# RWKV phase: ordering of the interleaved side projections on the tensor engine against the readers of the shared PSUM banks

A Trainium2 kernel in raw Bass, reviewed for correctness before it was run.

## The reference

~~~python
import math
import jax
import jax.numpy as jnp
from jax import lax
import numpy as np
D_MODEL = 1024
BATCH = 1
SEQ = 256
DEPTH = 2
RMS_EPS = 1e-6
CONV_WIDTH = 4
N_BRANCH = 3
LRU_WIDTH = 1024
LRU_BLOCKS = 16
LRU_BLOCK_DIM = LRU_WIDTH // LRU_BLOCKS
LRU_C = 8.0
GDN_HEADS = 8
GDN_DK = 128
GDN_DV = 128
GDN_QK_WIDTH = GDN_HEADS * GDN_DK
GDN_V_WIDTH = GDN_HEADS * GDN_DV
GDN_CHUNK = 64
RWKV_HEADS = 16
RWKV_HD = 64
RWKV_WIDTH = RWKV_HEADS * RWKV_HD
RWKV_DECAY_RANK = 64
RWKV_ICLR_RANK = 64
RWKV_GATE_RANK = 128
RWKV_GN_EPS = 64e-5
RWKV_SIZES = (RWKV_WIDTH, RWKV_WIDTH, RWKV_WIDTH, RWKV_DECAY_RANK, RWKV_ICLR_RANK, RWKV_GATE_RANK)
RWKV_IN_WIDTH = sum(RWKV_SIZES)
RWKV_OFFSETS = tuple(sum(RWKV_SIZES[:i + 1]) for i in range(len(RWKV_SIZES) - 1))
IN_SIZES = (LRU_WIDTH, LRU_WIDTH, 2 * GDN_QK_WIDTH + GDN_V_WIDTH, GDN_V_WIDTH, GDN_HEADS, GDN_HEADS, RWKV_IN_WIDTH, N_BRANCH * D_MODEL)
IN_WIDTH = sum(IN_SIZES)
IN_OFFSETS = tuple(sum(IN_SIZES[:i + 1]) for i in range(len(IN_SIZES) - 1))
PEER_HEADS = 8
PEER_NKEYS = 128
PEER_EXPERTS = PEER_NKEYS * PEER_NKEYS
PEER_DKEY = 256
PEER_HALF = PEER_DKEY // 2
PEER_TOPK = 16
PEER_BLOCK = 128
kernel_name = 'hybrid_rglru_gdn_rwkv7_peer_trunk'
def rmsnorm(x, w):
    xf = x.astype(jnp.float32)
    y = xf * lax.rsqrt(jnp.mean(xf * xf, axis=-1, keepdims=True) + RMS_EPS)
    return (y * w.astype(jnp.float32)).astype(x.dtype)
def l2norm(x):
    return x * lax.rsqrt(jnp.sum(x * x, axis=-1, keepdims=True) + RMS_EPS)
def causal_depthwise_conv(x, w):
    taps, seq = w.shape[0], x.shape[1]
    xp = jnp.pad(x, ((0, 0), (taps - 1, 0), (0, 0)))
    return sum(xp[:, j:j + seq] * w[j] for j in range(taps))
def token_shift(z, mu):
    z_prev = jnp.pad(z, ((0, 0), (1, 0), (0, 0)))[:, :-1]
    return z + mu * (z_prev - z)
def rglru_branch(u, gate, conv_w, conv_b, w_a, b_a, w_x, b_x, lam):
    bsz, seq, _ = u.shape
    f32 = jnp.float32
    xc = causal_depthwise_conv(u, conv_w) + conv_b
    xh = xc.reshape(bsz, seq, LRU_BLOCKS, LRU_BLOCK_DIM)
    r = jax.nn.sigmoid(jnp.einsum('btni,nij->btnj', xh, w_a).reshape(bsz, seq, LRU_WIDTH) + b_a)
    i = jax.nn.sigmoid(jnp.einsum('btni,nij->btnj', xh, w_x).reshape(bsz, seq, LRU_WIDTH) + b_x)
    log_a = (-LRU_C * r.astype(f32)) * jax.nn.softplus(-lam.astype(f32))
    a = jnp.exp(log_a)
    b = jnp.sqrt(-jnp.expm1(2.0 * log_a)) * (i * xc).astype(f32)
    def combine(left, right):
        a_l, b_l = left
        a_r, b_r = right
        return a_l * a_r, a_r * b_l + b_r
    _, h = lax.associative_scan(combine, (a, b), axis=1)
    return h.astype(u.dtype) * jax.nn.gelu(gate)
def chunked_gated_delta_rule(q, k, v, beta, g):
    bsz, seq, heads, dk = q.shape
    dv = v.shape[-1]
    c = GDN_CHUNK
    n = seq // c
    def to_chunks(t):
        t = t.reshape((bsz, n, c, heads) + t.shape[3:])
        return jnp.moveaxis(t, 3, 1)
    q, k, v, beta, g = (to_chunks(t) for t in (q, k, v, beta, g))
    g = jnp.cumsum(g, axis=-1)
    incl = jnp.tril(jnp.ones((c, c), dtype=bool))
    strict = jnp.tril(jnp.ones((c, c), dtype=bool), -1)
    decay = jnp.exp(jnp.where(incl, g[..., :, None] - g[..., None, :], -jnp.inf))
    k_beta = k * beta[..., None]
    a_mat = jnp.where(strict, jnp.einsum('bhnik,bhnjk->bhnij', k_beta, k) * decay, 0.0)
    lower = a_mat + jnp.eye(c, dtype=a_mat.dtype)
    rhs = jnp.concatenate([v * beta[..., None], k_beta * jnp.exp(g)[..., None]], axis=-1)
    sol = lax.linalg.triangular_solve(lower, rhs, left_side=True, lower=True, unit_diagonal=True)
    u_c, w_c = sol[..., :dv], sol[..., dv:]
    qk = jnp.einsum('bhnik,bhnjk->bhnij', q, k) * decay
    q_dec = q * jnp.exp(g)[..., None]
    k_dec = k * jnp.exp(g[..., -1:] - g)[..., None]
    g_tot = jnp.exp(g[..., -1])
    def step(state, inp):
        qk_n, qd_n, kd_n, u_n, w_n, gt_n = inp
        v_new = u_n - jnp.einsum('bhck,bhkv->bhcv', w_n, state)
        o = jnp.einsum('bhck,bhkv->bhcv', qd_n, state) + jnp.einsum('bhcs,bhsv->bhcv', qk_n, v_new)
        state = state * gt_n[..., None, None] + jnp.einsum('bhck,bhcv->bhkv', kd_n, v_new)
        return state, o
    xs = tuple(jnp.moveaxis(t, 2, 0) for t in (qk, q_dec, k_dec, u_c, w_c, g_tot))
    s0 = jnp.zeros((bsz, heads, dk, dv), q.dtype)
    _, o = lax.scan(step, s0, xs)
    return jnp.transpose(o, (1, 0, 3, 2, 4)).reshape(bsz, seq, heads, dv)
def gdn_branch(qkv, z, alpha, beta_pre, conv_w, a_log, dt_bias, norm_w):
    bsz, seq, _ = qkv.shape
    f32 = jnp.float32
    qkv = jax.nn.silu(causal_depthwise_conv(qkv, conv_w)).astype(f32)
    q, k, v = jnp.split(qkv, (GDN_QK_WIDTH, 2 * GDN_QK_WIDTH), axis=-1)
    q = l2norm(q.reshape(bsz, seq, GDN_HEADS, GDN_DK)) * (GDN_DK ** -0.5)
    k = l2norm(k.reshape(bsz, seq, GDN_HEADS, GDN_DK))
    v = v.reshape(bsz, seq, GDN_HEADS, GDN_DV)
    beta = jax.nn.sigmoid(beta_pre.astype(f32))
    g = -jnp.exp(a_log.astype(f32)) * jax.nn.softplus(alpha.astype(f32) + dt_bias.astype(f32))
    o = chunked_gated_delta_rule(q, k, v, beta, g)
    o = o * lax.rsqrt(jnp.mean(o * o, axis=-1, keepdims=True) + RMS_EPS) * norm_w.astype(f32)
    o = o * jax.nn.silu(z.astype(f32).reshape(bsz, seq, GDN_HEADS, GDN_DV))
    return o.reshape(bsz, seq, GDN_V_WIDTH).astype(z.dtype)
def rwkv7_branch(z_rw, mu, w0, w_up, a0, a_up, g_up, k_k, k_a, r_k, lnx_w, lnx_b):
    bsz, seq, _ = z_rw.shape
    f32 = jnp.float32
    zs = token_shift(z_rw, mu)
    r, k, v, wl, al, gl = jnp.split(zs, RWKV_OFFSETS, axis=-1)
    w_log = -jax.nn.softplus(-(w0 + jnp.tanh(wl) @ w_up)) - 0.5
    decay = jnp.exp(-jnp.exp(w_log.astype(f32)))
    a = jax.nn.sigmoid(a0 + al @ a_up)
    gate = jax.nn.sigmoid(gl) @ g_up
    heads = lambda t: t.astype(f32).reshape(bsz, seq, RWKV_HEADS, RWKV_HD)
    kk = l2norm(heads(k * k_k))
    k = k * (1.0 + (a - 1.0) * k_a)
    r_h, k_h, v_h, a_h, w_h = heads(r), heads(k), heads(v), heads(a), heads(decay)
    def step(state, inp):
        r_t, w_t, k_t, v_t, kk_t, kka_t = inp
        s_kk = jnp.einsum('bhvk,bhk->bhv', state, kk_t)
        state = state * w_t[:, :, None, :] - s_kk[..., None] * kka_t[:, :, None, :] + v_t[..., None] * k_t[:, :, None, :]
        return state, jnp.einsum('bhvk,bhk->bhv', state, r_t)
    xs = tuple(jnp.swapaxes(t, 0, 1) for t in (r_h, w_h, k_h, v_h, kk, kk * a_h))
    s0 = jnp.zeros((bsz, RWKV_HEADS, RWKV_HD, RWKV_HD), f32)
    _, o = lax.scan(step, s0, xs)
    o = jnp.swapaxes(o, 0, 1)
    mean = jnp.mean(o, axis=-1, keepdims=True)
    var = jnp.mean(jnp.square(o - mean), axis=-1, keepdims=True)
    o = ((o - mean) * lax.rsqrt(var + RWKV_GN_EPS)).reshape(bsz, seq, RWKV_WIDTH)
    o = o * lnx_w.astype(f32) + lnx_b.astype(f32)
    bonus = jnp.sum(r_h * k_h * r_k.astype(f32), axis=-1, keepdims=True) * v_h
    o = (o + bonus.reshape(bsz, seq, RWKV_WIDTH)) * gate.astype(f32)
    return o.astype(z_rw.dtype)
def hybrid_mixer(xn, w_in, lru_conv_w, lru_conv_b, lru_w_a, lru_b_a, lru_w_x, lru_b_x, lru_lambda,
                 gdn_conv_w, gdn_a_log, gdn_dt_bias, gdn_norm_w,
                 rwkv_mu, rwkv_w0, rwkv_w_up, rwkv_a0, rwkv_a_up, rwkv_g_up, rwkv_k_k, rwkv_k_a,
                 rwkv_r_k, rwkv_lnx_w, rwkv_lnx_b, merge_b, p_lru, p_gdn, p_rwkv, w_out):
    z = xn @ w_in
    u_lru, g_lru, qkv, z_gdn, alpha, beta_pre, z_rw, z_merge = jnp.split(z, IN_OFFSETS, axis=-1)
    y_a = rglru_branch(u_lru, g_lru, lru_conv_w, lru_conv_b, lru_w_a, lru_b_a, lru_w_x, lru_b_x, lru_lambda)
    y_b = gdn_branch(qkv, z_gdn, alpha, beta_pre, gdn_conv_w, gdn_a_log, gdn_dt_bias, gdn_norm_w)
    y_c = rwkv7_branch(z_rw, rwkv_mu, rwkv_w0, rwkv_w_up, rwkv_a0, rwkv_a_up, rwkv_g_up, rwkv_k_k,
                       rwkv_k_a, rwkv_r_k, rwkv_lnx_w, rwkv_lnx_b)
    g_a, g_b, g_c = jnp.split(jax.nn.sigmoid(z_merge + merge_b), N_BRANCH, axis=-1)
    merged = g_a * (y_a @ p_lru) + g_b * (y_b @ p_gdn) + g_c * (y_c @ p_rwkv)
    return merged @ w_out
def peer_ffn(xn, w_query, sub_keys, expert_u, expert_v):
    bsz, seq, dim = xn.shape
    q = (xn @ w_query).reshape(bsz, seq, PEER_HEADS, 2, PEER_HALF)
    s = jnp.einsum('bthsc,hsnc->bthsn', q, sub_keys).astype(jnp.float32)
    top_s, top_i = lax.top_k(s, PEER_TOPK)
    cand_s = (top_s[..., 0, :, None] + top_s[..., 1, None, :]).reshape(bsz, seq, PEER_HEADS, PEER_TOPK * PEER_TOPK)
    cand_i = (top_i[..., 0, :, None] * PEER_NKEYS + top_i[..., 1, None, :]).reshape(bsz, seq, PEER_HEADS, PEER_TOPK * PEER_TOPK)
    best_s, best_pos = lax.top_k(cand_s, PEER_TOPK)
    expert_idx = jnp.take_along_axis(cand_i, best_pos, axis=-1)
    gate = jax.nn.softmax(best_s, axis=-1)
    n_blocks = (bsz * seq) // PEER_BLOCK
    x_blk = xn.reshape(n_blocks, PEER_BLOCK, dim)
    i_blk = expert_idx.reshape(n_blocks, PEER_BLOCK, PEER_HEADS * PEER_TOPK)
    g_blk = gate.reshape(n_blocks, PEER_BLOCK, PEER_HEADS * PEER_TOPK)
    def block(args):
        xb, ib, gb = args
        u = jnp.take(expert_u, ib, axis=0)
        act = gb.astype(xb.dtype) * jax.nn.gelu(jnp.einsum('pkd,pd->pk', u, xb))
        vv = jnp.take(expert_v, ib, axis=0)
        return jnp.einsum('pk,pkd->pd', act, vv)
    y = lax.map(block, (x_blk, i_blk, g_blk))
    return y.reshape(bsz, seq, dim)
def setup_inputs(seed: int = 0) -> dict:
    key = jax.random.key(seed)
    ks = iter(jax.random.split(key, 48))
    f32 = jnp.float32
    L = DEPTH
    def normal(shape, scale):
        return scale * jax.random.normal(next(ks), shape, f32)
    def uniform(shape, lo, hi):
        return jax.random.uniform(next(ks), shape, f32, lo, hi)
    x = normal((BATCH, SEQ, D_MODEL), 1.0)
    norm_mix_w = 1.0 + normal((L, D_MODEL), 0.02)
    norm_ffn_w = 1.0 + normal((L, D_MODEL), 0.02)
    final_norm_w = 1.0 + normal((D_MODEL,), 0.02)
    w_in = normal((L, D_MODEL, IN_WIDTH), D_MODEL ** -0.5)
    lru_conv_w = normal((L, CONV_WIDTH, LRU_WIDTH), CONV_WIDTH ** -0.5)
    lru_conv_b = normal((L, LRU_WIDTH), 0.02)
    lru_w_a = normal((L, LRU_BLOCKS, LRU_BLOCK_DIM, LRU_BLOCK_DIM), LRU_BLOCK_DIM ** -0.5)
    lru_b_a = normal((L, LRU_WIDTH), 0.02)
    lru_w_x = normal((L, LRU_BLOCKS, LRU_BLOCK_DIM, LRU_BLOCK_DIM), LRU_BLOCK_DIM ** -0.5)
    lru_b_x = normal((L, LRU_WIDTH), 0.02)
    a_pow = uniform((L, LRU_WIDTH), 0.9, 0.999) ** (1.0 / LRU_C)
    lru_lambda = jnp.log(a_pow) - jnp.log1p(-a_pow)
    gdn_conv_w = normal((L, CONV_WIDTH, 2 * GDN_QK_WIDTH + GDN_V_WIDTH), CONV_WIDTH ** -0.5)
    gdn_a_log = jnp.log(uniform((L, GDN_HEADS), 1.0, 16.0))
    dt = jnp.exp(uniform((L, GDN_HEADS), math.log(1e-3), math.log(1e-1)))
    gdn_dt_bias = dt + jnp.log(-jnp.expm1(-dt))
    gdn_norm_w = 1.0 + normal((L, GDN_DV), 0.02)
    rwkv_mu = uniform((L, RWKV_IN_WIDTH), 0.0, 1.0)
    rwkv_w0 = uniform((L, RWKV_WIDTH), -6.5, -1.5)
    rwkv_w_up = normal((L, RWKV_DECAY_RANK, RWKV_WIDTH), 0.5 * RWKV_DECAY_RANK ** -0.5)
    rwkv_a0 = normal((L, RWKV_WIDTH), 0.1)
    rwkv_a_up = normal((L, RWKV_ICLR_RANK, RWKV_WIDTH), 0.5 * RWKV_ICLR_RANK ** -0.5)
    rwkv_g_up = normal((L, RWKV_GATE_RANK, RWKV_WIDTH), RWKV_GATE_RANK ** -0.5)
    rwkv_k_k = 0.85 + normal((L, RWKV_WIDTH), 0.02)
    rwkv_k_a = 1.0 + normal((L, RWKV_WIDTH), 0.02)
    rwkv_r_k = normal((L, RWKV_HEADS, RWKV_HD), 0.1)
    rwkv_lnx_w = 1.0 + normal((L, RWKV_WIDTH), 0.02)
    rwkv_lnx_b = normal((L, RWKV_WIDTH), 0.02)
    merge_b = normal((L, N_BRANCH * D_MODEL), 0.02)
    p_lru = normal((L, LRU_WIDTH, D_MODEL), LRU_WIDTH ** -0.5)
    p_gdn = normal((L, GDN_V_WIDTH, D_MODEL), GDN_V_WIDTH ** -0.5)
    p_rwkv = normal((L, RWKV_WIDTH, D_MODEL), RWKV_WIDTH ** -0.5)
    w_out = normal((L, D_MODEL, D_MODEL), D_MODEL ** -0.5)
    peer_wq = normal((L, D_MODEL, PEER_HEADS * PEER_DKEY), D_MODEL ** -0.5)
    peer_keys = normal((L, PEER_HEADS, 2, PEER_NKEYS, PEER_HALF), PEER_HALF ** -0.5)
    peer_u = normal((L, PEER_EXPERTS, D_MODEL), D_MODEL ** -0.5)
    peer_v = normal((L, PEER_EXPERTS, D_MODEL), PEER_TOPK ** -0.5)
    return {'x': x, 'norm_mix_w': norm_mix_w, 'norm_ffn_w': norm_ffn_w, 'final_norm_w': final_norm_w,
            'w_in': w_in, 'lru_conv_w': lru_conv_w, 'lru_conv_b': lru_conv_b, 'lru_w_a': lru_w_a,
            'lru_b_a': lru_b_a, 'lru_w_x': lru_w_x, 'lru_b_x': lru_b_x, 'lru_lambda': lru_lambda,
            'gdn_conv_w': gdn_conv_w, 'gdn_a_log': gdn_a_log, 'gdn_dt_bias': gdn_dt_bias,
            'gdn_norm_w': gdn_norm_w, 'rwkv_mu': rwkv_mu, 'rwkv_w0': rwkv_w0, 'rwkv_w_up': rwkv_w_up,
            'rwkv_a0': rwkv_a0, 'rwkv_a_up': rwkv_a_up, 'rwkv_g_up': rwkv_g_up, 'rwkv_k_k': rwkv_k_k,
            'rwkv_k_a': rwkv_k_a, 'rwkv_r_k': rwkv_r_k, 'rwkv_lnx_w': rwkv_lnx_w, 'rwkv_lnx_b': rwkv_lnx_b,
            'merge_b': merge_b, 'p_lru': p_lru, 'p_gdn': p_gdn, 'p_rwkv': p_rwkv, 'w_out': w_out,
            'peer_wq': peer_wq, 'peer_keys': peer_keys, 'peer_u': peer_u, 'peer_v': peer_v}
def reference(x, norm_mix_w, norm_ffn_w, final_norm_w, w_in, lru_conv_w, lru_conv_b, lru_w_a,
              lru_b_a, lru_w_x, lru_b_x, lru_lambda, gdn_conv_w, gdn_a_log, gdn_dt_bias, gdn_norm_w,
              rwkv_mu, rwkv_w0, rwkv_w_up, rwkv_a0, rwkv_a_up, rwkv_g_up, rwkv_k_k, rwkv_k_a,
              rwkv_r_k, rwkv_lnx_w, rwkv_lnx_b, merge_b, p_lru, p_gdn, p_rwkv, w_out,
              peer_wq, peer_keys, peer_u, peer_v):
    h = x
    for l in range(DEPTH):
        xn = rmsnorm(h, norm_mix_w[l])
        h = h + hybrid_mixer(xn, w_in[l], lru_conv_w[l], lru_conv_b[l], lru_w_a[l], lru_b_a[l],
                             lru_w_x[l], lru_b_x[l], lru_lambda[l], gdn_conv_w[l], gdn_a_log[l],
                             gdn_dt_bias[l], gdn_norm_w[l], rwkv_mu[l], rwkv_w0[l], rwkv_w_up[l],
                             rwkv_a0[l], rwkv_a_up[l], rwkv_g_up[l], rwkv_k_k[l], rwkv_k_a[l],
                             rwkv_r_k[l], rwkv_lnx_w[l], rwkv_lnx_b[l], merge_b[l], p_lru[l],
                             p_gdn[l], p_rwkv[l], w_out[l])
        xn = rmsnorm(h, norm_ffn_w[l])
        h = h + peer_ffn(xn, peer_wq[l], peer_keys[l], peer_u[l], peer_v[l])
    return rmsnorm(h, final_norm_w)
_drawn_inputs = setup_inputs
def setup_inputs(seed=0):
    import zlib
    import numpy as np
    out = dict(_drawn_inputs(seed))
    spreads = {}
    factors = {'final_norm_w': 8.969,
     'lru_b_a': 39.851,
     'lru_b_x': 25.425,
     'gdn_norm_w': 3.149,
     'rwkv_w_up': 3.196,
     'rwkv_k_k': 10.956,
     'rwkv_k_a': 2.931,
     'rwkv_lnx_w': 3.082,
     'rwkv_lnx_b': 3.033,
     'merge_b': 4.129,
     'norm_ffn_w': 3.018}
    for name, (base, spread) in spreads.items():
        noise = np.random.default_rng([zlib.crc32(name.encode()), seed]).standard_normal(out[name].shape)
        drawn = base * np.exp(spread * noise) if base else spread * noise
        out[name] = jnp.asarray(drawn.astype(out[name].dtype))
    for name, factor in factors.items():
        out[name] = (out[name] * factor).astype(out[name].dtype)
    return out
~~~

## The kernel before

This version failed with a data race:

~~~text
PsumBankConflict: PSUM bank conflict (core 0): PE WRITE(bank0) and the earlier Activation READ(bank0) both use PSUM bank 0, partitions 0-31, and nothing orders them: the earlier instruction is Activation instruction #27 and engine PE is only synchronized with Activation instructions through #26. Two engines may not access one 2048-byte PSUM bank within the same 32-partition quadrant at the same time, reads included and whether or not their bytes overlap (here partitions 0-127 on Activation and 0-127 on PE): the bank is one single-ported RAM per partition and the hardware does not arbitrate. On trn2 the NEFF runs to completion and NRT reports TRAINIUM_NC_ERROR_TYPE_PSUM_COLLISION (NRT_EXEC_COMPLETED_WITH_ERR, code 1004), a colliding read can return corrupted data and a colliding Activation or DVE write is mostly dropped; measured for every pairing of a PE write, an Activation read or write and a DVE read or write in one block, clean across quadrants and across banks. Order the two with a semaphore wait, or put them on different banks. (neuron-cc's scheduler fences such pairs, in a pass concourse does not run; Tile serializes the accesses to each PSUM bank.)
Prior Instruction I-1582 : ACT Activation wait:S[rw_w_used]>=10 out=[dt.float32@arena_set+9164:[[32768, 128], [1, 256]]] in=[dt.float32@bank0_set:[[512, 128], [1, 256]], 0, dt.float32@arena_set+8274:[[32768, 128], [1, 1]], 0] func=ActivationFunctionType.Copy  update:S[rwA_act]++1
[cut]
~~~

Parts that the change does not touch are left out, as marked.

~~~python
import math
from contextlib import ExitStack
import concourse.bass as bass
from concourse import mybir
F32 = mybir.dt.float32
U32 = mybir.dt.uint32
F32R = mybir.dt.float32r
ALU = mybir.AluOpType
ACT = mybir.ActivationFunctionType
AX = mybir.AxisListType
P = 128
T = 256
D = 1024
KT = D // P
NB = T // P
L = 2
EPS = 1e-6
GN_EPS = 64e-5
LRU_C = 8.0
HD = 64
CH = 64
GDN_SCALE = 128 ** -0.5
DECAY = math.exp(-0.5)
TOPK = 16
PH = 8
NK = 128
LRU_COLS = ["w0", "w1", "w2", "w3", "cb", "ba", "bx", "lam"]
RWKV_COLS = ["mu_r", "mu_k", "mu_v", "w0", "a0", "k_k", "k_a", "r_k", "ln_w", "ln_b"]
RWKV_MADE = ["om_r", "om_k", "om_v", "om_ka"]
GDN_COLS = [f"{x}{j}" for x in "qkv" for j in range(4)]
N_LEVELS = 6
CONST_COLS = [("ident", P), ("ones", P), ("blk64", P), ("upto", P), ("after", P), ("gmask", 2 * P),
# ... lines 33 to 63 left out
def _program(nc, ctx, A, out, book):
    def sb(name, shape, dt=F32):
        return ctx.enter_context(nc.sbuf_tensor(name, shape, dt))
    def sem(name):
        return ctx.enter_context(nc.semaphore(name))
# ... lines 69 to 90 left out
    ARENA = 32768
    arena_at = -(-nc.sbuf_base // 32) * 32
    arena = sb("arena", [P, ARENA])
    MIXER = ARENA - 4 * KT * T
# ... lines 95 to 99 left out
    banks = [ctx.enter_context(nc.psum_tensor(f"bank{i}", [P, 512], F32)) for i in range(8)]
# ... lines 101 to 116 left out
    PEER = base.at_
    ya, yb, yc = base(KT, T), base(KT, T), base(KT, T)
    BRANCH = base.at_
# ... lines 120 to 127 left out
    def rmsnorm(tag, w, dst, ahead=None):
        V, E, S, G = steps(tag + "_vec"), steps(tag + "_pe"), steps(tag + "_act"), steps(tag + "_pool")
# ... lines 130 to 132 left out
        VEC = 5
# ... lines 134 to 176 left out
    class Split:
        PRIME = 4
# ... lines 179 to 231 left out
    class Lru:
# ... lines 233 to 244 left out
        def tensor(self, te):
            S, E = self.S, self.E
# ... lines 247 to 302 left out
            v.scalar_tensor_tensor(bb, rr, 1.0, bb, ALU.add, ALU.mult).then_inc(V.sem, V.one("b2"))
            tile(1)
            tile(2)
            v.wait_ge(S.sem, S.at("b"))
            v.tensor_tensor(bb, bb, ii, ALU.mult).then_inc(V.sem, V.one("bx"))
            for k in range(KT):
                if k in (0, 4):
                    tile(3 + k // 4)
                v.wait_ge(V.sem, V.now())
                v.tensor_tensor_scan(rr[:, k, :], aa[:, k, :], bb[:, k, :], 0.0, ALU.mult, ALU.add)\
                    .then_inc(V.sem, V.one("scan"))
            v.wait_ge(V.sem, V.now())
            v.wait_ge(S.sem, S.at("gelu"))
            tile(5)
            v.tensor_tensor(ya, ya, rr, ALU.mult).then_inc(V.sem, V.one("ya"))
            v.wait_ge(V.sem, V.now())
    halves = (slice(0, CH), slice(CH, P))
    passed = lsem("rwB_passed")
    def invert64_pe(te, E, S, V, G, i, NLM, T_, TT, X, bX, bY, bYT, fill, whole=False):
        view = lambda b: b[:, 0:4 * CH].rearrange("p (m c) -> p m c", m=4)
        def blocks(out, left, right):
            for m in range(4):
                for rows in halves:
                    mm = te.matmul(view(out)[rows, m], left[rows, m], right[rows, m], start=True, stop=True)
            return mm
        for lev in range(1, N_LEVELS):
            t = f"inv{lev}"
            te.wait_ge(G.sem, G.at(f"{t}mask", i))
            te.wait_ge(*((S.sem, S.at("invT", i)) if lev == 1 else (V.sem, V.at(f"inv{lev - 1}T", i))))
            te.sem_inc(passed, 1)
            blocks(bX, NLM[:, lev - 1], T_).then_inc(E.sem, E.one(f"{t}X"))
            fill(lev, 0)
            te.wait_ge(S.sem, S.at(f"{t}X", i))
            if lev > 1:
                te.wait_ge(V.sem, V.at(f"inv{lev - 1}TT", i))
            te.sem_inc(passed, 1)
            if whole or lev < N_LEVELS - 1:
                blocks(bY, TT, X).then_inc(E.sem, E.one(f"{t}Y"))
            blocks(bYT, X, TT).then_inc(E.sem, E.one(f"{t}YT"))
            fill(lev, 1)
    def invert64_act(a, E, S, i, X, bX, fill):
        for lev in range(1, N_LEVELS):
            a.wait_ge(E.sem, E.at(f"inv{lev}X", i))
            a.activation(X, bX[:, 0:4 * CH].rearrange("p (m c) -> p m c", m=4), ACT.Copy).then_inc(S.sem, S.one(f"inv{lev}X"))
            fill(lev)
    def invert64_vec(v, E, V, i, T_, TT, bY, bYT, fill, whole=None):
        view = lambda b: b[:, 0:4 * CH].rearrange("p (m c) -> p m c", m=4)
        for lev in range(1, N_LEVELS):
            last = lev == N_LEVELS - 1
            if not last or whole is not None:
                v.wait_ge(E.sem, E.at(f"inv{lev}Y", i))
                v.tensor_tensor(T_, T_, view(bY), ALU.add).then_inc(V.sem, V.one(f"inv{lev}T"))
            v.wait_ge(E.sem, E.at(f"inv{lev}YT", i))
            if last and whole is not None:
                for rows in halves:
                    v.tensor_tensor(whole[rows, :, rows], TT[rows], view(bYT)[rows], ALU.add).then_inc(V.sem, V.one(f"inv{lev}TT"))
            else:
                v.tensor_tensor(TT, TT, view(bYT), ALU.add).then_inc(V.sem, V.one(f"inv{lev}TT"))
            fill(lev)
    gdn_loaded = [lsem(f"gd_tile{s}") for s in range(4)]
    gdn_loaded_g = [lsem(f"gdG_tile{s}") for s in range(4)]
    merge_loaded = [lsem(f"mg_tile{s}") for s in range(4)]
    merge_loaded_out = [lsem(f"wo_tile{s}") for s in range(4)]
    def gdn_tile_a(sp, l, i, s):
        sp.dma_start(ring[:, s % 4, :], A["w_gdn"][l, i, s]).then_inc(gdn_loaded[s % 4], 16)
    def gdn_tile_g(sp, l, i, n):
        sp.dma_start(ring[:, 4 + n, :], A["w_gdn_side"][l, i, n]).then_inc(gdn_loaded_g[n], 16)
    def merge_tile(sp, l, k):
        sp.dma_start(ring[:, k % 4, :], A["p_gdn"][l, k]).then_inc(merge_loaded[k % 4], 16)
    def merge_tile_out(sp, l, k):
        sp.dma_start(ring[:, 4 + k % 4, :], A["w_out"][l, k]).then_inc(merge_loaded_out[k % 4], 16)
    rwkv_loaded = [lsem(f"rw_tile{s}") for s in range(4)]
    rwkv_loaded_f = [lsem(f"rwF_tile{s}") for s in range(5)]
    rwkv_loaded_lora = lsem("rw_lora_tiles")
    F_SLOT = 3
    def rwkv_tile(sp, l, i, s):
        sp.dma_start(ring[:, s, :], A["w_rwkv"][l, i, s]).then_inc(rwkv_loaded[s], 16)
    def rwkv_side_tile(sp, l, i, n):
        sp.dma_start(ring[:, F_SLOT + n, :], A["w_side"][l, i, n]).then_inc(rwkv_loaded_f[n], 16)
    def rwkv_first_tiles(sp, l):
        for s in range(2):
            sp.dma_start(ring[:, 6 + s, :], A["w_rwkv_lora"][l, s]).then_inc(rwkv_loaded_lora, 16)
        for s in range(3):
            rwkv_tile(sp, l, 0, s)
        for n in range(3):
            rwkv_side_tile(sp, l, 0, n)
    def rwkv_phase(l):
        NI = KT
        VA, SA, EA = steps("rwA_vec", True), steps("rwA_act", True), steps("rwA_pe", True)
        V, S, E, G = steps("rwB_vec", True), steps("rwB_act", True), steps("rwB_pe", True), steps("rwB_pool", True)
        VF, SF, EF = steps("rwF_vec", True), steps("rwF_act", True), steps("rwF_pe", True)
        W = Split("rw")
        x_high, x_low = lsem("rw_x_high"), lsem("rw_x_low")
        number = {"r": 0, "k": 1, "v": 2, "f2": 9, "f3": 10, "f4": 11}
        tile = lambda what, i: 6 * i + number[what]
        parity = lambda what: number[what] % 2
        V0, S0, E0 = steps("rw0_vec"), steps("rw0_act"), steps("rw0_pe")
        loaded, loaded_f, wload = rwkv_loaded, rwkv_loaded_f, rwkv_loaded_lora
        pload = lsem("rw_params")
        r_ = Region(BRANCH)
        NC_, NM = len(RWKV_COLS), len(RWKV_MADE)
        par = r_(KT, NC_)
        made = r_(KT, NM)
        lru_par = r_(KT, len(LRU_COLS))
        merge_b = r_(3, KT)
        small = r_(2 * P)
        lmu, lom = r_(2), r_(2)
        Z = r_(3, T)
        WA, SG = r_(T), r_(T)
        (kkr, sq, sg, cs, cm, Pm, Pp, Pi, rs, aa, kk, kf, kp, rk, nb, NBt, KH, bv, gt, y) = (r_(T) for _ in range(20))
        KR = r_(NB, 2, P)
        BK = r_(4, P)
        Vt = r_(NB, P)
        G1, G2 = r_(4, 2, CH), r_(4, 2, CH)
        NLM = r_(5, 4, CH)
        T_, TT, X = r_(4, CH), r_(4, CH), r_(4, CH)
        AVO = r_(4, P)
        Rs, Um, St, SP, t1 = r_(P), r_(P), r_(P), r_(P), r_(P)
        sqo = r_(4, HD)
        mu4, va4 = r_(4), r_(4)
        assert r_.at_ <= MIXER
        c = {n: k for k, n in enumerate(RWKV_COLS)}
        lc = {n: k for k, n in enumerate(LRU_COLS)}
        cmade = {n: k for k, n in enumerate(RWKV_MADE)}
        b2, b3, b4, b5, b6, b7 = banks[2:8]
        ps_in = [banks[s % 2][:, 0:T] for s in range(3)]
        f_bank = [banks[n][:, 0:T] for n in (0, 1, 1, 0, 1)]
        O = AVO[:, 2:4]
        O4 = O.rearrange("p b (h c) -> p (b h) c", h=2)
        def col(i, name):
            return par[:, i, c[name]:c[name] + 1] if name in c else made[:, i, cmade[name]:cmade[name] + 1]
        with nc.Block() as block:
            @block.sync
            def _(sp):
                sp.dma_start(consts64[:, :], A["consts64"]).then_inc(pload, 16)
                sp.dma_start(par, A["rwkv_par"][l]).then_inc(pload, 16)
                sp.dma_start(lmu, A["rwkv_lora_par"][l]).then_inc(pload, 16)
                sp.dma_start(small, A["rwkv_up"][l, 0]).then_inc(loaded[3], 16)
                sp.dma_start(lru_par, A["lru_par"][l]).then_inc(pload, 16)
                sp.dma_start(merge_b, A["merge_b"][l]).then_inc(pload, 16)
                sp.wait_ge(E0.sem, E0.at("lora1"))
                for n in range(3, 5):
                    rwkv_side_tile(sp, l, 0, n)
                with sp.Fori(1, NI) as i:
                    for s, what in enumerate("rkv"):
                        W.free(sp, tile(what, i - 1))
                        rwkv_tile(sp, l, i, s)
                    sp.wait_ge(E.sem, E.before("gate", i))
                    sp.dma_start(small, A["rwkv_up"][l, i]).then_inc(loaded[3], 16)
                    for n in range(5):
                        if n < 2:
                            sp.wait_ge(EF.sem, EF.before(f"f{n}", i))
                        else:
                            W.free(sp, tile(f"f{n}", i - 1))
                        rwkv_side_tile(sp, l, i, n)
                for s, what in enumerate("rkv"):
                    W.free(sp, tile(what, NI - 1))
                    gdn_tile_a(sp, l, 0, s)
                sp.wait_ge(EF.sem, EF.at("f0", NI - 1))
                gdn_tile_a(sp, l, 0, 3)
                for n in range(4):
                    if n == 0:
                        sp.wait_ge(EF.sem, EF.at("f1", NI - 1))
                    else:
                        W.free(sp, tile(f"f{n + 1}", NI - 1))
                    gdn_tile_g(sp, l, 0, n)
            def pe_piece(te, i, j, first=False):
                s, part = divmod(j, 4)
                if part == 0:
                    if s == 2:
                        te.wait_ge(VA.sem, VA.at("shift0", i))
                    elif not first:
                        te.wait_ge(*((SF.sem, SF.at("f0", i - 1)) if s == 0 else (VF.sem, VF.at("tap3", i - 1))))
                W.project(te, ps_in[s], tile("rkv"[s], i), parity("rkv"[s]), part)
            def norm_sums(te, i):
                te.wait_ge(VA.sem, VA.at("sq", i))
                te.matmul(b6[:, 0:T], blk64, sq, start=True, stop=True).then_inc(EA.sem, EA.one("ss"))
            def norm_squares(v, i):
                v.wait_ge(VA.sem, VA.now(i))
                v.tensor_scalar(kkr, Z[:, 1], col(i, "k_k"), None, ALU.mult).then_inc(VA.sem, VA.one())
                v.wait_ge(VA.sem, VA.now(i))
                v.tensor_tensor(sq, kkr, kkr, ALU.mult).then_inc(VA.sem, VA.one("sq"))
            def norm_shifted(v, i):
                v.wait_ge(EA.sem, EA.at("ss", i))
                v.tensor_scalar(rs, b6[:, 0:T], EPS, None, ALU.add).then_inc(VA.sem, VA.one("rs0"))
            def norm_roots(a, i):
                a.wait_ge(VA.sem, VA.at("rs0", i))
                a.activation(rs, rs, ACT.Sqrt).then_inc(SA.sem, SA.one("rs"))
            def norm_reciprocals(v, i):
                v.wait_ge(SA.sem, SA.at("rs", i))
                v.reciprocal(rs, rs).then_inc(VA.sem, VA.one())
            def norm_keys(v, i):
                v.wait_ge(VA.sem, VA.now(i))
                v.tensor_tensor(kk, kkr, rs, ALU.mult).then_inc(VA.sem, VA.one("kk"))
            def pe_side(te, i, js, more):
                for j in js:
                    n, part = divmod(j, 4)
                    if part == 0:
                        if n < 2:
                            te.wait_ge(loaded_f[n], 16 * i + 16)
                        if n < 2:
                            te.wait_ge(SF.sem, SF.before(f"f{n + 3}", i))
                        elif n == 4:
                            te.wait_ge(SF.sem, SF.at("f2", i))
                        elif more:
                            te.wait_ge(VA.sem, VA.at(f"shift{n - 1}", i + 1))
                        else:
                            te.wait_ge(*((VF.sem, VF.at("tap3", i)) if n == 2 else (SF.sem, SF.at("f0", i))))
                    if n < 2:
                        mm = project(te, f_bank[n], F_SLOT + n, ks=range(2 * part, 2 * part + 2))
                        if part == 3:
                            mm.then_inc(EF.sem, EF.one(f"f{n}"))
                    else:
                        W.project(te, f_bank[n], tile(f"f{n}", i), parity(f"f{n}"), part)
            def act_round(a, i, *whats):
                for what in whats:
                    s = "rkv".find(what)
                    a.wait_ge(loaded[s] if s >= 0 else loaded_f[int(what[1])], 16 * i + 16)
                    W.round(a, ring[:, s if s >= 0 else F_SLOT + int(what[1])], tile(what, i), parity(what))
            def vec_rest(v, i, what, halves=(0, 1)):
                s = "rkv".find(what)
                W.rest(v, ring[:, s if s >= 0 else F_SLOT + int(what[1])], tile(what, i), parity(what), halves)
            def act_side(a, i, n):
                if n < 2:
                    a.wait_ge(EF.sem, EF.at(f"f{n}", i))
                else:
                    W.done(a, tile(f"f{n}", i))
                if n == 0:
                    a.activation(ya[:, i], f_bank[n], ACT.Copy).then_inc(SF.sem, SF.one("f0"))
                elif n == 1:
                    a.activation(yb[:, i], f_bank[n], ACT.Identity, bias=lru_par[:, i, lc["cb"]:lc["cb"] + 1],
                                 scale=lru_par[:, i, lc["w3"]:lc["w3"] + 1]).then_inc(SF.sem, SF.one("f1"))
                else:
                    a.activation(zg[:, n - 2, i], f_bank[n], ACT.Identity, bias=merge_b[:, n - 2, bass.ds(i, 1)])\
                        .then_inc(SF.sem, SF.one(f"f{n}"))
            def vec_taps(v, i):
                v.wait_ge(SF.sem, SF.at("f1", i))
                for sh in (1, 2, 3):
                    if sh > 1:
                        v.wait_ge(VF.sem, VF.now(i))
                    v.scalar_tensor_tensor(yb[:, i, sh:T], f_bank[1][:, 0:T - sh], lru_par[:, i, 3 - sh:4 - sh],
                                           yb[:, i, sh:T], ALU.mult, ALU.add).then_inc(VF.sem, VF.one(f"tap{sh}"))
            def act_piece(a, i, s):
                if s == 0:
                    a.wait_ge(V.sem, V.before("bv", i))
                    a.wait_ge(E.sem, E.before("vT", i))
                W.done(a, tile("rkv"[s], i))
                a.activation(Z[:, s, :], ps_in[s], ACT.Copy, scale=col(i, "om_" + "rkv"[s])).then_inc(SA.sem, SA.one(f"z{s}"))
            def vec_piece(v, i, s):
                v.wait_ge(SA.sem, SA.at(f"z{s}", i))
                v.scalar_tensor_tensor(Z[:, s, 1:T], ps_in[s][:, 0:T - 1], col(i, "mu_" + "rkv"[s]), Z[:, s, 1:T],
                                       ALU.mult, ALU.add).then_inc(VA.sem, VA.one(f"shift{s}"))
            def pe_body(te, i, more):
                def fill(lev, y):
                    if more:
                        pe_piece(te, i + 1, 2 * lev + y)
                def side(*js):
                    pe_side(te, i, js, more)
                EF.begin()
                E.begin()
                if more:
                    EA.begin()
                rows = lambda q: slice(64 * q, 64 * q + 64)
                side(0)
                te.wait_ge(loaded[3], 16 * i + 16)
                te.wait_ge(V.sem, V.before("y0", i))
                te.matmul(b2[:, 0:T], small[rows(0), 0:P], WA[rows(0), :], start=True, stop=True).then_inc(E.sem, E.one("w"))
                te.matmul(b3[:, 0:T], small[rows(1), 0:P], WA[rows(1), :], start=True, stop=True).then_inc(E.sem, E.one("a"))
                te.matmul(b4[:, 0:T], small[:, P:2 * P], SG, start=True, stop=True).then_inc(E.sem, E.one("gate"))
                for b in range(NB):
                    mm = te.transpose(b6[:, b * P:(b + 1) * P], Z[:, 2, b * P:(b + 1) * P], ident)
                mm.then_inc(E.sem, E.one("vT"))
                side(1, 2)
                te.wait_ge(V.sem, V.at("rk", i))
                te.matmul(b7[:, 0:T], blk64, rk, start=True, stop=True).then_inc(E.sem, E.one("bonus"))
                side(3, 4, 5, 6, 7)
                te.wait_ge(V.sem, V.at("KH", i))
                for x, src in enumerate((NBt, KH)):
                    for b in range(NB):
                        mm = te.transpose(b5[:, (2 * x + b) * P:(2 * x + b + 1) * P], src[:, b * P:(b + 1) * P], ident)
                mm.then_inc(E.sem, E.one("bkT"))
                te.wait_ge(S.sem, S.at("gate", i))
                te.wait_ge(S.sem, S.at("a", i))
                te.wait_ge(V.sem, V.at("bv", i))
                te.sem_inc(passed, 1)
                for x, (src, bk) in enumerate(((NBt, (b2, b4)), (KH, (b3, b7)))):
                    for b in range(NB):
                        for hh, hf in ((0, 0), (1, 1), (0, 1), (1, 0)):
                            tok = slice(b * P + hf * CH, b * P + (hf + 1) * CH)
                            mm = te.matmul(bk[hh][rows(hf), b * P:(b + 1) * P].rearrange("p (x c) -> p x c", x=2),
                                           src[rows(hh), tok], KR[rows(hh), b, :, rows(hf)], start=True, stop=True)
                    mm.then_inc(E.sem, E.one(f"g{x}"))
                fill(0, 0)
                fill(0, 1)
                if not more:
                    W.skip(te, W.used, tile("r", NI), 3, W.PRIME)
                te.wait_ge(S.sem, S.at("BK", i))
                te.wait_ge(V.sem, V.at("TT0", i))
                te.sem_inc(passed, 1)
                for m in range(4):
                    for hf in range(2):
                        mm = te.matmul(b5[rows(hf), m * CH:(m + 1) * CH], TT[rows(hf), m], ident64[rows(hf)], start=True, stop=True)
                mm.then_inc(E.sem, E.one("T0"))
                te.wait_ge(S.sem, S.at("Vt", i))
                te.wait_ge(V.sem, V.at("m11", i))
                te.sem_inc(passed, 1)
                for x in range(2):
                    for b in range(NB):
                        for hh in range(2):
                            for hf in range(2):
                                mm = te.matmul(b6[rows(hf), x * T + b * P + hh * HD:x * T + b * P + hh * HD + HD],
                                               G2[rows(hf), 2 * hh + b, x], Vt[rows(hf), b, hh * HD:(hh + 1) * HD], start=True, stop=True)
                mm.then_inc(E.sem, E.one("AV"))
                invert64_pe(te, E, S, V, G, i, NLM, T_, TT, X, b2, b3, b4, fill)
                te.wait_ge(V.sem, V.at("inv5TT", i))
                te.wait_ge(S.sem, S.at("AVO", i))
                te.sem_inc(passed, 1)
                for q in range(T // CH):
                    b, hf = divmod(q, 2)
                    if q:
                        te.wait_ge(V.sem, V.at(f"S{q - 1}", i))
                        te.matmul(b5[rows(hf), 0:P], KR[:, b, 0, rows(hf)], St, start=True, stop=True).then_inc(E.sem, E.one(f"R{q}"))
                        side(2 * q + 7)
                        te.wait_ge(V.sem, V.at(f"R{q}", i))
                        te.sem_inc(passed, 1)
                    rhs = Rs if q else AVO[:, 0]
                    for hh in range(2):
                        mm = te.matmul(b7[rows(hf), hh * HD:(hh + 1) * HD], TT[rows(hf), 2 * hh + b], rhs[rows(hf), hh * HD:(hh + 1) * HD],
                                       start=True, stop=True)
                    mm.then_inc(E.sem, E.one(f"U{q}"))
                    if q:
                        te.wait_ge(V.sem, V.at(f"o{q - 1}", i))
                        te.matmul(b3[rows(hf), 0:P], KR[:, b, 1, rows(hf)], St, start=True, stop=False)
                    side(2 * q + 8)
                    if q == 0 and more:
                        norm_sums(te, i + 1)
                    te.wait_ge(S.sem, S.at(f"U{q}", i))
                    te.sem_inc(passed, 1)
                    if q < 3:
                        te.matmul(b2[:, 0:P], BK[rows(hf), 2 + b], Vt[rows(hf), b], start=True, stop=False)
                        te.matmul(b2[:, 0:P], BK[rows(hf), b], Um[rows(hf)], start=False, stop=True).then_inc(E.sem, E.one(f"S{q}"))
                    for hh in range(2):
                        mm = te.matmul(b3[rows(hf), hh * HD:(hh + 1) * HD], G1[rows(hf), 2 * hh + b, 1], Um[rows(hf), hh * HD:(hh + 1) * HD],
                                       start=(q == 0), stop=(hh == 1) or q == 0)
                    mm.then_inc(E.sem, E.one(f"O{q}"))
                side(15, 16, 17, 18, 19)
                te.wait_ge(V.sem, V.at("on", i))
                for b in range(NB):
                    mm = te.transpose(b4[:, b * P:(b + 1) * P], O[:, b], ident)
                mm.then_inc(E.sem, E.one("yT"))
                E.end()
                EF.end()
                if more:
                    EA.end()
            @block.tensor
            def _(te):
                te.wait_ge(wload, 32)
                for s in range(2):
                    project(te, banks[2 + s][:, 0:T], 6 + s).then_inc(E0.sem, E0.one(f"lora{s}"))
                te.sem_inc(W.used, W.PRIME)
                E.prime(te)
                EF.prime(te)
                EA.prime(te)
                EA.begin()
                te.wait_ge(x_low, 2)
                for j in range(12):
                    pe_piece(te, 0, j, first=True)
                W.skip(te, W.used, 3, 3, W.PRIME)
                norm_sums(te, 0)
                EA.end()
                te.wait_ge(S0.sem, S0.at("SG"))
                with te.Fori(0, NI - 1) as i:
                    pe_body(te, i, True)
                pe_body(te, NI - 1, False)
            def act_body(a, i, more):
                def fill(n):
                    if more and n in (2, 4):
                        act_piece(a, i + 1, n // 2 - 1)
                    if n == 1 and more:
                        act_round(a, i + 1, "v")
                    if n == 3:
                        if not more:
                            W.skip(a, W.high, tile("r", NI), 3)
                        act_round(a, i, "f2")
                    if n == 5:
                        act_round(a, i, "f3")
                if more:
                    SA.begin()
                SF.begin()
                S.begin()
                a.wait_ge(E.sem, E.at("w", i))
                a.activation(sg, b2[:, 0:T], ACT.Sigmoid, bias=col(i, "w0")).then_inc(S.sem, S.one("sg"))
                a.wait_ge(E.sem, E.at("a", i))
                a.activation(aa, b3[:, 0:T], ACT.Sigmoid, bias=col(i, "a0")).then_inc(S.sem, S.one("a"))
                a.wait_ge(E.sem, E.at("gate", i))
                a.wait_ge(V.sem, V.before("y2", i))
                a.activation(gt, b4[:, 0:T], ACT.Copy).then_inc(S.sem, S.one("gate"))
                a.wait_ge(V.sem, V.at("cm", i))
                a.activation(Pp, cs, ACT.Exp, scale=-DECAY).then_inc(S.sem, S.one("Pp"))
                a.activation(Pm, cm, ACT.Exp, scale=-DECAY).then_inc(S.sem, S.one("Pm"))
                a.activation(Pi, cs, ACT.Exp, scale=DECAY).then_inc(S.sem, S.one("Pi"))
# ... lines 704 to 768 left out
            def vec_body(v, i, more):
# ... lines 770 to 781 left out
                if more:
                    VA.begin()
                VF.begin()
                V.begin()
                v.wait_ge(VA.sem, VA.at("kk", i))
                v.wait_ge(S.sem, S.at("sg", i))
                v.tensor_tensor_scan(cs, restart, sg, 0.0, ALU.mult, ALU.add).then_inc(V.sem, V.one())
# ... lines 789 to 885 left out
                if more:
                    VA.end()
            @block.vector
            def _(v):
# ... lines 890 to 898 left out
                for s in range(2):
                    dst = (WA, SG)[s]
                    v.wait_ge(S0.sem, S0.at(f"l{s}"))
                    v.scalar_tensor_tensor(dst[:, 1:T], banks[2 + s][:, 0:T - 1], lmu[:, s:s + 1], dst[:, 1:T],
                                           ALU.mult, ALU.add).then_inc(V0.sem, V0.one(f"shift{s}"))
                VA.prime(v)
                V.prime(v)
                VF.prime(v)
                vec_rest(v, 0, "k")
                vec_rest(v, 0, "v")
                VA.begin()
                for s in range(3):
                    vec_piece(v, 0, s)
# ... lines 912 to 915 left out
                norm_keys(v, 0)
                VA.end()
                W.skip(v, W.low, 3, 3)
                with v.Fori(0, NI - 1) as i:
# ... lines 920 to 933 left out
    def gdn_phase(l):
        NI = 4
        VA, SA, EA = steps("gdA_vec", True), steps("gdA_act", True), steps("gdA_pe", True)
        V, S, E, G = steps("gdB_vec", True), steps("gdB_act", True), steps("gdB_pe", True), steps("gdB_pool", True)
        VG, EG = steps("gdG_vec", True), steps("gdG_pe", True)
# ... lines 939 to 948 left out
        GA = r_(4, 16)
        st = r_(4, 4)
        Z = r_(8, T)
        GZ = r_(2, T)
        GB = r_(2, 4, P)
        sq, rs = r_(4, T), r_(4, T)
        lru = Lru(r_.at_)
        KQ = r_(4, 2, P)
        KN, DT, DTs, DTi, eg, nkbe, qe = (r_(4, P) for _ in range(7))
        NLT, QKT, Kt, Vt = r_(4, P), r_(4, P), r_(4, P), r_(4, P)
        NLM = r_(5, 4, CH)
        T_, TT, X = r_(4, CH), r_(4, CH), r_(4, CH)
        TW = r_(4, P)
        Us, Rs, St = r_(2, P), r_(2, P), r_(2, P)
        O = r_(NB, 2, P)
# ... lines 964 to 972 left out
        with nc.Block() as block:
# ... lines 974 to 1003 left out
            def pe_piece(te, i, s, parts=range(4), first=False):
                for part in parts:
                    if part == 0:
                        te.wait_ge(loaded[s % 4], 32 * i + 16 * (s // 4) + 16)
                        if s >= 2:
                            te.wait_ge(VA.sem, VA.at(f"tap3_{s - 2}", i))
                        elif not first:
                            te.wait_ge(VG.sem, VG.at(f"g{s + 1}", i - 1))
# ... lines 1012 to 1041 left out
            def vec_piece(v, i, s):
# ... lines 1043 to 1045 left out
                for sh in (1, 2, 3):
                    if sh > 1:
                        v.wait_ge(VA.sem, VA.now(i))
                    tap = 4 * (s // 2) + 3 - sh
                    v.scalar_tensor_tensor(Z[:, s, sh:T], ps_a[s][:, 0:T - sh], par[:, 2 * i + s % 2, tap:tap + 1],
                                           Z[:, s, sh:T], ALU.mult, ALU.add).then_inc(VA.sem, VA.one(f"tap{sh}_{s}"))
            def pe_body(te, i, more):
                def fill(n, y):
# ... lines 1054 to 1168 left out
            def act_body(a, i, more):
# ... lines 1170 to 1175 left out
                a.wait_ge(SA.sem, SA.at("z7", i))
                a.wait_ge(VA.sem, VA.at("tap3_5", i))
                a.wait_ge(V.sem, V.before("y", i))
                a.activation(Z[:, 0:6], Z[:, 0:6], ACT.Silu).then_inc(S.sem, S.one("silu"))
# ... lines 1180 to 1236 left out
            def vec_body(v, i, more):
# ... lines 1238 to 1240 left out
                if more:
                    VA.begin()
                VG.begin()
                V.begin()
# ... lines 1245 to 1318 left out
                if more:
                    VA.end()
            @block.vector
            def _(v):
# ... lines 1323 to 1332 left out
                lru.vector_first(v)
                VA.prime(v)
                V.prime(v)
                VG.prime(v)
                VA.begin()
                lru.vector(v, lambda s: vec_piece(v, 0, s))
                VA.end()
                v.wait_ge(S0.sem, S0.at("erev"))
                v.wait_ge(lru.S.sem, lru.S.at("zg"))
# ... lines 1342 to 1358 left out
    def merge_phase(l):
        V, E = steps("mg_vec", True), steps("mg_pe", True)
        V2, E2 = steps("wo_vec", True), steps("wo_pe", True)
        VS = steps("mg0_vec")
# ... lines 1363 to 1415 left out
    PQ = Region(PEER)
    scores = PQ(NB, 2 * PH, NK)
    GATES = arena[:, :].rearrange("p (j t) -> p j t", t=T)
    EARLY, KEPT, EARLY_FIRST = 16, 16, 4
    FIRST_EARLY = NK - EARLY
# ... lines 1421 to 1434 left out
    NQ = 2 * PH
# ... lines 1436 to 1447 left out
    def peer_topk_phase(l):
        V, S, E = steps("tk_vec"), steps("tk_act"), steps("tk_pe")
        SQ, EQ = steps("pq_act", True), steps("pq_pe", True)
        SU, EU = steps("tu_act"), steps("tu_pe")
        r_ = Region(query_region.at_)
        q = r_(2, P)
        NS, HALF = 2 * PH, TOPK // 2
        ROWS = TOPK + 1
# ... lines 1456 to 1465 left out
        WORST = -3.0e38
# ... lines 1467 to 1612 left out
    def peer_gate_phase(l):
        NG = T // 4
        FIRST = 4
# ... lines 1616 to 1698 left out
    def peer_expert_phase(l):
        FIRST = 4
        UJ = 4
        NA, NE, NU = KEPT, EARLY, NK - KEPT - EARLY
        H = KT * P // 2
# ... lines 1704 to 1897 left out
    with nc.Fori(0, L) as l:
        with nc.sbuf_tensor("zg", [P, 3, KT, T], F32) as zg, nc.sbuf_tensor("ring", [P, 8, KT * P], F32) as ring, \
                nc.sbuf_tensor("made_of_shapes64", [P, 9, CH], F32) as consts64:
# ... lines 1901 to 1906 left out
        with nc.sbuf_tensor("peer_area", [P, 62 * 256], F32):
# ... lines 1908 to 2011 left out
def kernel(**inputs):
# ... lines 2013 to 2017 left out
    for _ in range(2):
        nc = bacc.Bacc("TRN2", target_bir_lowering=False, num_devices=1)
        A = {k: nc.dram_tensor("in_" + k, a.shape, mybir.dt.from_np(a.dtype), kind="ExternalInput").ap()
             for k, a in arrays.items()}
        out = nc.dram_tensor("out_y", (P, KT, T), F32, kind="ExternalOutput").ap()
# ... lines 2023 to 2028 left out
~~~

## The change

The change orders the first side projection of each RWKV trip, `f0`, which writes PSUM bank 0, after the last reader of the `v` projection in the same bank. The tensor engine now waits for the vector step `shift2` of trip `i`. That step itself waits for the scalar engine's `z2`, so both reads of bank 0 are finished before `f0` overwrites it. In the steady loop the wait has already been met by `f3` of the trip before, so it costs something only on the first trip.

~~~diff
--- before.py
+++ after.py
@@ -499,8 +499,10 @@
                     n, part = divmod(j, 4)
                     if part == 0:
                         if n < 2:
                             te.wait_ge(loaded_f[n], 16 * i + 16)
+                        if n == 0:
+                            te.wait_ge(VA.sem, VA.at("shift2", i))
                         if n < 2:
                             te.wait_ge(SF.sem, SF.before(f"f{n + 3}", i))
                         elif n == 4:
                             te.wait_ge(SF.sem, SF.at("f2", i))
~~~

## The check

The check is the build for the chip, then a run in the instruction-level simulator with its race detector on. The run must end, and the outputs must be finite and agree with the reference within bounds. The ways it can end:

A. it passes
B. a data race: two accesses to the same memory (SBUF, PSUM or DRAM) that nothing orders, a PSUM bank conflict among them
C. a semaphore race: a wait that different increments can meet, or an increment or clear that is not ordered with a wait and can change what the wait sees
D. deadlock or hang: instructions wait on each other for ever, whether the build finds the cycle, the simulator stops, or the run times out
E. NaN or inf turns up in an output or on the way
F. wrong values: finite, but they differ from the reference by more than the check allows
G. a read of memory that was never written or still holds another tile's data, or an access out of bounds
H. the build refuses the kernel: no space, an operand or instruction that the hardware rules do not allow, or a check of the builder such as low-precision accumulation
I. the chip stops the program with an error

## The review, before the run

**The reported conflict.** `ps_in[2]` and `f_bank[0]` are both bank 0. The wait value 10 on `rw_w_used` in the message fits the prologue's `v` tile: `PRIME` of 4 plus two counts for each of three tiles. The read is then `z2` of trip 0, and the PE write is `side(0)` of trip 0. The new `te.wait_ge(VA.sem, VA.at("shift2", i))` follows `z2` through `v.wait_ge(SA.sem, SA.at(f"z{s}", i))`. It also covers the vector read of bank 0 and the completion of `Z[:, 2]`, which the `vT` transposes read. This conflict is closed.

**Later trips.** In body i, `f3` already waits for `VA.at("shift2", i+1)`, so the new wait is redundant in body i+1. `f0` also waits for `SF.before("f3", i)`, the reader of `f3` in bank 0. Safe.

**Deadlock.** `shift2` of trip i is produced in the prologue or in vector body i-1. It needs PE work of body i-1 up to the `O0` matmuls, pieces 8 to 11 among it, all of which comes before the wait in PE order. The last body uses trip 7, produced in vector body 6. No cycle, and no increment was added, so the counts are unchanged.

**Bank 1.** `f1` on trip 0 follows `shift1`, because `sq` is computed from `Z[:, 1]` and PE waited for `sq`. Next come `k` after `tap3`, `f2` after `shift1` of i+1, `f4` after `SF f2`, and the next `f1` after `SF.before("f4")`. Safe.

**Bank 0 within a body.** `r` follows `SF f0`, `v` follows `shift0`, and `f3` follows `shift2`. Safe.

**Bank 6, the least trusted place.** In the prologue `norm_sums(te, 0)` writes `b6[:, 0:T]`, and the vector engine reads it in `norm_shifted`: `v.tensor_scalar(rs, b6[:, 0:T], EPS, ...)`, step `rs0`. PE then enters body 0 and writes the same columns with `te.transpose(b6[:, b * P:(b + 1) * P], Z[:, 2, ...], ident)`.

Between `ss` and these transposes PE waits for:
- `S0.at("SG")`;
- `loaded_f[0]`, and the new `shift2`;
- `SF.before("f3", 0)`, and `loaded[3]`;
- `V.before("y0", 0)`.

On trip 0 the last of these is met by `V.prime(v)`, which stands before the prologue's pieces and so before `rs0`. `SG` and the `SF` wait give nothing either: the old message shows that PE, having passed both, knew Activation only up to the instruction before `z2`. The wait for `sq` cannot help, because `rs0` depends on `ss`, which depends on `sq`.

Only `shift2` could order `rs0`, and only if `rs0` precedes it on the vector queue. The old failure shows that `sq` precedes `shift2`. The four hidden lines before `norm_keys(v, 0)` fit `if s == 1:`, `norm_squares`, `norm_shifted`, `norm_reciprocals`. With the last two outside the loop, `rs0` follows `shift2`. PE is then released before the read that it must respect, and a PE write meets an unordered vector read in bank 6.

In steady state the hazard looks covered. PE waits for `V.at("on", i)` before leaving body i, and `rs0` of i+1 very probably stands earlier in vector order. Trip 0 has no such wait. The earlier run stopped at `side(0)`, before these transposes, so its message says nothing about this pair.

If `norm_shifted` stands before the third piece, the new wait covers this too. That order would hold `shift2` behind the `ss` matmul, so it seems less likely.

**Other checks.** `b6` before `ss` in the loop: PE waits for `S.at("AVO", i)` first. Safe. Banks 2 to 4 on trip 0: the readers of the lora projections precede `SG`. Safe. Shapes, dtypes and numerics are not touched. Code beyond the old stopping point has not been proved by that run.

Chances: A 0.27, B 0.61, C 0.02, D 0.03, E 0.01, F 0.04, G 0.01, H 0.01, I 0.00.

Forecast: B

## The result

The version failed with a data race.

~~~text
PsumBankConflict: PSUM bank conflict (core 0): PE WRITE(bank6) and the earlier DVE READ(bank6) both use PSUM bank 6, partitions 0-31, and nothing orders them: the earlier instruction is DVE instruction #24 and engine PE is only synchronized with DVE instructions through #23. Two engines may not access one 2048-byte PSUM bank within the same 32-partition quadrant at the same time, reads included and whether or not their bytes overlap (here partitions 0-127 on DVE and 0-127 on PE): the bank is one single-ported RAM per partition and the hardware does not arbitrate. On trn2 the NEFF runs to completion and NRT reports TRAINIUM_NC_ERROR_TYPE_PSUM_COLLISION (NRT_EXEC_COMPLETED_WITH_ERR, code 1004), a colliding read can return corrupted data and a colliding Activation or DVE write is mostly dropped; measured for every pairing of a PE write, an Activation read or write and a DVE read or write in one block, clean across quadrants and across banks. Order the two with a semaphore wait, or put them on different banks. (neuron-cc's scheduler fences such pairs, in a pass concourse does not run; Tile serializes the accesses to each PSUM bank.)
Prior Instruction I-2025 : DVE TensorScalarPtr wait:S[rwA_pe]>=2 out=[dt.float32@arena_set+11980:[[32768, 128], [1, 256]]] in=[dt.float32@bank6_set:[[512, 128], [1, 256]], 0.000001] op0=AluOpType.add reverse0=False op1=AluOpType.bypass reverse1=False apply_transpose=False is_tensor_scalar_addr=False is_scalar_tensor_tensor=False is_tensor_tensor_scan=False negate_second_output=False  update:S[rwA_vec]++1
Current Instruction I-589 :  PE Matmult out=[dt.float32@bank6_set:[[512, 128], [1, 128]]] in=[dt.float32@made_of_shapes_set:[[1280, 128], [1, 128]], dt.float32@arena_set+9164:[[32768, 128], [1, 128]]] start_tensor_calc=True stop_tensor_calc=True is_transpose=True tile_size=(128, 128) tile_position=(0, 0) 
~~~

## The repair

A later version passed the same check. Against the failing version:

~~~diff
--- before.py
+++ after.py
@@ -565,18 +565,19 @@
                 if more:
                     EA.begin()
                 rows = lambda q: slice(64 * q, 64 * q + 64)
                 side(0)
                 te.wait_ge(loaded[3], 16 * i + 16)
                 te.wait_ge(V.sem, V.before("y0", i))
                 te.matmul(b2[:, 0:T], small[rows(0), 0:P], WA[rows(0), :], start=True, stop=True).then_inc(E.sem, E.one("w"))
                 te.matmul(b3[:, 0:T], small[rows(1), 0:P], WA[rows(1), :], start=True, stop=True).then_inc(E.sem, E.one("a"))
                 te.matmul(b4[:, 0:T], small[:, P:2 * P], SG, start=True, stop=True).then_inc(E.sem, E.one("gate"))
+                te.wait_ge(VA.sem, VA.at("rs0", i))
                 for b in range(NB):
                     mm = te.transpose(b6[:, b * P:(b + 1) * P], Z[:, 2, b * P:(b + 1) * P], ident)
                 mm.then_inc(E.sem, E.one("vT"))
                 side(1, 2)
                 te.wait_ge(V.sem, V.at("rk", i))
                 te.matmul(b7[:, 0:T], blk64, rk, start=True, stop=True).then_inc(E.sem, E.one("bonus"))
                 side(3, 4, 5, 6, 7)
                 te.wait_ge(V.sem, V.at("KH", i))
                 for x, src in enumerate((NBt, KH)):
~~~

## Why

**The fault.** On PSUM bank 6, a vector read and a later PE write have nothing that orders them. The prior instruction in the message is a `TensorScalarPtr` on `bank6_set` with `op0=AluOpType.add`, the constant 0.000001 and `wait:S[rwA_pe]>=2`. That is `norm_shifted`: `v.tensor_scalar(rs, b6[:, 0:T], EPS, None, ALU.add)`, step `rs0`.

The current instruction is a PE transpose that reads `arena_set+9164` and writes the first 128 columns of bank 6. In the earlier conflict the scalar engine wrote 256 elements at the same address, waiting for `rw_w_used` at 10. This fits `z2` of trip 0, so 9164 is the start of `Z[:, 2]`. The PE instruction is therefore the `b = 0` transpose of `te.transpose(b6[:, b * P:(b + 1) * P], Z[:, 2, b * P:(b + 1) * P], ident)`.

**The order of events on trip 0.**
1. In its prologue PE issues `norm_sums(te, 0)`, which writes `b6[:, 0:T]` after waiting for `sq`.
2. PE enters body 0. `side(0)` waits for `shift2`, and then come the waits for `loaded[3]` and `V.before("y0", i)`.
3. PE writes banks 2, 3 and 4, and then transposes into bank 6.
4. `rs0` reads bank 6 at some time after `ss`.

None of these waits implies step 4. `V.before("y0", 0)` is met by `V.prime(v)`, which stands ahead of the prologue's pieces. The wait for `sq` is too early, because `rs0` needs `ss` and `ss` needs `sq`.

That leaves the new wait for `shift2`. A wait on a step covers the vector instructions up to that step. The message says PE knows DVE through #23 and that the read is #24, so `rs0` lies just beyond what PE has waited for. #23 is most likely `shift2`, the latest vector step that PE has asked for.

**What the change did.** It removed the reported conflict on bank 0. This run gets past `side(0)` and stops at the transposes that follow it. The bank 6 pair was present before the change, but the earlier run ended before reaching it.

**The repair.** Its only line is `te.wait_ge(VA.sem, VA.at("rs0", i))`, placed directly before the transposes. `rs0` increments `VA.sem` from the reading instruction itself, so once PE passes this wait the read has finished.

It cannot close a cycle. `rs0` of trip `i` depends on `ss` of trip `i`, which PE issues in its prologue or in the body before. The last body has `rs0` of trip 7, made in vector body 6.

This is a cure and does not merely silence the check: it orders the two accesses that collided, and the version with it passed. The `shift2` wait is still needed, because `side(0)` writes bank 0 before PE reaches the new wait.

**Not settled.** The lines between the prologue's `vec_piece` loop and `norm_keys(v, 0)` are left out, so the place of `norm_shifted` is inferred from #23 and #24. Whether trips after 0 were already ordered, by the wait for `on` at the end of a PE body, depends on vector body lines that are left out. Waiting for `rs0` in place of `shift2` in `side(0)` should cover both banks if `rs0` always follows `shift2`; not run.

## On a chip

Yes, if the two accesses overlap in time: by the Trainium skill's page "PSUM — Partial Sum Buffer", a PE write against a VectorE read on one bank and quadrant is not arbitrated, raises `PSUM_COLLISION` with status 1004, and can give the read wrong data. By the code, the transposes also overwrite the very columns that `rs0` reads, so a late read would spoil the key norms even without a collision. How often the timing on a chip would bring the two together is shown by nothing above.

## The review in hindsight

The review was right in the letter, the bank, the two instructions and the trip. What decided it was going on past the reported conflict to the later PE writes on banks last read by another engine, and testing each wait between `ss` and the transposes for what it implies on trip 0.

Two steps carried it. One was seeing that `V.before("y0", 0)` is met by `V.prime(v)` and so does not order `rs0`. The other was "Only `shift2` could order `rs0`, and only if `rs0` precedes it on the vector queue", which reduced the question to the order of two vector instructions.

That order lies in lines that are left out. The review inferred that `rs0` follows `shift2` and named the case in which the change would have covered bank 6 as well. The message, with #24 read and #23 known, agrees with the inference. No real flaw shows.

## What to carry to other kernels

A race detector that stops at the first conflict says nothing of the accesses after it. When a change adds one wait for one reported bank, walk on from there and list, for every later PE write, the last access to that bank by each other engine and the wait that covers it.

Check the first trip apart from the steady loop, because a wait on the trip before may be met by a priming increment and then orders nothing that comes after that increment. A wait covers the other engine only up to the step it names, so a reader one instruction later is still free to collide.
